# A change to a kernel

A Trainium2 kernel in raw Bass. Each change is traced through the code before it is run; then its result is given, and at the end why.

## The inputs

From the reference program:

~~~python
D_MODEL = 1024
BATCH = 1
SEQ = 512
DEPTH = 1
GRID_W = 64
MEM_LEN = 256
HEAD_DIM = 64
NA_HEADS = 8
NA_WIDTH = NA_HEADS * HEAD_DIM
CONV_WIDTH = D_MODEL - NA_WIDTH
MIX_WIDTH = NA_WIDTH + CONV_WIDTH
CONV_K = 3
NA_WIN_ROWS = 8
NA_WIN_COLS = 16
MEM_HEADS = 4
MEM_HEAD_DIM = 128
MEM_WIDTH = MEM_HEADS * MEM_HEAD_DIM
N_EXPERTS = 16
EC_CAPACITY_FACTOR = 2
EXPERT_FF = 2048
LN_EPS = 1e-5
DN_ALPHA = (2 * DEPTH) ** 0.25
DN_BETA = (8 * DEPTH) ** -0.25
kernel_name = "hybrid_na2d_shortconv_memxattn_ecmoe"
_drawn_inputs = setup_inputs
def setup_inputs(seed: int = 0) -> dict:
    key = jax.random.key(seed)
    ks = jax.random.split(key, 20)
    nrm = lambda k, shape, scale: jax.random.normal(k, shape, jnp.float32) * scale
    L = DEPTH
    return {
        "x": nrm(ks[0], (BATCH, SEQ, D_MODEL), 1.0),
        "mem": nrm(ks[1], (BATCH, MEM_LEN, D_MODEL), 1.0),
        "w_in": nrm(ks[2], (L, D_MODEL, 3 * NA_WIDTH + 3 * CONV_WIDTH), D_MODEL ** -0.5),
        "na_rpb": nrm(ks[3], (L, NA_HEADS, 2 * NA_WIN_ROWS - 1, 2 * NA_WIN_COLS - 1), 0.1),
        "conv_w": nrm(ks[4], (L, CONV_K, CONV_WIDTH), CONV_K ** -0.5),
        "w_mix_out": nrm(ks[5], (L, MIX_WIDTH, D_MODEL), MIX_WIDTH ** -0.5 * DN_BETA),
        "ln1_g": 1.0 + nrm(ks[6], (L, D_MODEL), 0.02),
        "ln1_b": nrm(ks[7], (L, D_MODEL), 0.02),
        "w_mem_q": nrm(ks[8], (L, D_MODEL, MEM_WIDTH), D_MODEL ** -0.5),
        "w_mem_k": nrm(ks[9], (L, D_MODEL, MEM_WIDTH), D_MODEL ** -0.5),
        "w_mem_v": nrm(ks[10], (L, D_MODEL, MEM_WIDTH), D_MODEL ** -0.5),
        "w_mem_out": nrm(ks[11], (L, MEM_WIDTH, D_MODEL), MEM_WIDTH ** -0.5 * DN_BETA),
        "ln2_g": 1.0 + nrm(ks[12], (L, D_MODEL), 0.02),
        "ln2_b": nrm(ks[13], (L, D_MODEL), 0.02),
        "w_router": nrm(ks[14], (L, D_MODEL, N_EXPERTS), D_MODEL ** -0.5),
        "w_exp_gate": nrm(ks[15], (L, N_EXPERTS, D_MODEL, EXPERT_FF), D_MODEL ** -0.5),
        "w_exp_up": nrm(ks[16], (L, N_EXPERTS, D_MODEL, EXPERT_FF), D_MODEL ** -0.5),
        "w_exp_down": nrm(ks[17], (L, N_EXPERTS, EXPERT_FF, D_MODEL), EXPERT_FF ** -0.5 * DN_BETA),
        "ln3_g": 1.0 + nrm(ks[18], (L, D_MODEL), 0.02),
        "ln3_b": nrm(ks[19], (L, D_MODEL), 0.02),
    }
def setup_inputs(seed=0):
    import zlib
    import numpy as np
    out = dict(_drawn_inputs(seed))
    spreads = {}
    factors = {'na_rpb': 8.0,
     'ln1_b': 2.804,
     'ln3_g': 24.741,
     'ln3_b': 24.153,
     'ln2_g': 2.678,
     'ln2_b': 3.719}
    for name, (base, spread) in spreads.items():
        noise = np.random.default_rng([zlib.crc32(name.encode()), seed]).standard_normal(out[name].shape)
        drawn = base * np.exp(spread * noise) if base else spread * noise
        out[name] = __import__('jax').numpy.asarray(drawn.astype(out[name].dtype))
    for name, factor in factors.items():
        out[name] = (out[name] * factor).astype(out[name].dtype)
    return out
~~~

## The kernel

This version passes the check below. Parts that the changes do not touch are left out, as marked.

~~~python
from contextlib import ExitStack
import concourse.bass as bass
import numpy as np
from concourse import mybir
F32 = mybir.dt.float32
F32R = mybir.dt.float32r
ALU = mybir.AluOpType
ACT = mybir.ActivationFunctionType
AX = mybir.AxisListType.X
P = 128
D, S, M = 1024, 512, 256
KT, TT, MT = D // P, S // P, M // P
# ... lines 13 to 19 stand in the diff
ALPHA = float(2 ** 0.25)
EPS = 1e-5
FMIN = float(np.finfo(np.float32).min)
SLOT = 4096
SLOTS = 8
FIRST = 3
EXTRA = 8
# ... lines 27 to 37 stand in the diff
    c[:, C_ID:C_ID + P] = i[:, None] == i[None, :]
# ... lines 39 to 66 stand in the diff
OUT_SLOT = ((1, 2), (4, 5))
MQ_GROUPS = 4
# ... lines 69 to 75 stand in the diff
            return ctx.enter_context(nc.sbuf_tensor(name, [P, *shape], F32))
        def sem(name):
            return ctx.enter_context(nc.semaphore(name))
        ring = sb("ring", SLOTS * SLOT)
        res = sb("res", TT, D)
        xT = sb("xT", KT, S)
        yt = sb("yt", SLOT)
        work = sb("work", 6 * 512)
        kv = sb("kv", 2048)
        ln = sb("ln", 2, D)
        cst = sb("cst", C_N)
        cw = sb("cw", 3, 4)
        wr = sb("wr", KT, E)
        stat = sb("stat", 96)
        def parts(name, tensor, at, *shape):
            return nc.alloc_sbuf_tensor_at(name, [P, *shape], F32R, offset=nc.lookup_mloc(tensor).addr + 4 * at)
        x_hi = parts("x_hi", xT, 0, KT, S)
        x_lo = parts("x_lo", ring, 3 * SLOT, KT, S)
        piece = parts("piece", ring, 2 * SLOT, 2, 2, KT, P)
        y_hi = parts("y_hi", yt, 0, KT, S)
        y_lo = parts("y_lo", ring, 6 * SLOT, KT, S)
        out_w = [[parts(f"out_w{n}{a}", ring, OUT_SLOT[n][a] * SLOT, 2, 4, 512) for a in range(2)] for n in range(2)]
        mq_w = [parts("mq_hi", ring, 7 * SLOT, KT, 512), parts("mq_lo", ring, 0, KT, 512)]
        o_hi = parts("o_hi", yt, 2048, MH, S)
# ... lines 100 to 112 stand in the diff
        pr = [work[:, 1024 + 512 * b:1536 + 512 * b].rearrange("p (j n) -> p j n", j=2) for b in range(2)]
        prT = [work[:, 2048 + 512 * b:2560 + 512 * b].rearrange("p (j n) -> p j n", j=4) for b in range(2)]
        kmT = kv[:, 0:1024].rearrange("p (h m) -> p h m", h=MH)
        vm = kv[:, 1024:2048].rearrange("p (a n) -> p a n", a=MT)
        ident = cst[:, C_ID:C_ID + P]
# ... lines 118 to 130 left out
        afft, chosen, top8 = work[0:E, 0:512], work[0:E, 512:1024], work[0:E, 1024:1032]
        nmax = [stat[:, 2 * b:2 * b + 2] for b in range(2)]
        ssum = [stat[:, 4 + 2 * b:6 + 2 * b] for b in range(2)]
# ... lines 134 to 145 left out
        junk = work[:, 0:D]
        lmax = stat[:, 32:36]
        lsum = stat[:, 36:40]
        lrec = stat[:, 40:44]
# ... lines 150 to 164 stand in the diff
        mo_hi_split, mo_lo_split, mem_hi = sem("mo_hi_split"), sem("mo_lo_split"), sem("mem_hi")
        att_hi, conv_gated, conv_hi, x1_hi = (sem(n) for n in ("att_hi", "conv_gated", "conv_hi", "x1_hi"))
        exp_in = [sem(f"exp_in{s}") for s in range(SLOTS)]
        extra_in = [sem(f"extra_in{n}") for n in range(EXTRAS)]
        half_in, y_started = sem("half_in"), sem("y_started")
        exp_used = sem("exp_used")
        turned = sem("turned")
        turn_kept = [sem(f"turn_kept{b}") for b in range(2)]
# ... lines 173 to 182 stand in the diff
        logits_done, lmaxed, lexped, aff_ready, chosen_ready, ranked = (
            sem(n) for n in ("logits_done", "lmaxed", "lexped", "aff_ready", "chosen_ready", "ranked"))
        half_picked, picked, mixed, mix_kept = (sem(n) for n in ("half_picked", "picked", "mixed", "mix_kept"))
# ... lines 186 to 200 stand in the diff
            n, k = g // 4, OUT_K[g % 4]
            raw = pre_chunk(CH_OUT + n)[:, k:k + 2, :]
# ... lines 203 to 209 stand in the diff
            if first and j == EXTRA:
                return xT[:, :, :].rearrange("p k t -> p (k t)").rearrange("p (k n) -> p k n", k=4)
            s = exp_slot(j, first)
            return ring[:, s * SLOT:(s + 1) * SLOT].rearrange("p (k n) -> p k n", k=4)
# ... lines 214 to 222 left out
        def exp_src(pair, j):
            e, n = 2 * pair + j // CPE, j % CPE
            if n < 8:
                g, w, k = n // 4, (wg_v, wu_v)[n % 2], 4 * (n % 4 // 2)
# ... lines 227 to 241 stand in the diff
                    for h, semaphore in enumerate((half_in, landed)):
                        sp.dma_start(exp_chunk(j, first)[:, 2 * h:2 * h + 2], exp_src(pair, j)[:, 2 * h:2 * h + 2])\
# ... lines 244 to 254 stand in the diff
            load_pre(CH_MK)
            sp.wait_ge(lo_split, 8)
            load_pre(CH_MV)
            sp.wait_ge(lo_split, 12)
            load_pre(5)
            sp.wait_ge(projected, PJ_MV)
            load_pre(6)
            sp.wait_ge(projected, PJ_C)
            load_pre(7)
# ... lines 264 to 269 stand in the diff
            load_pre(CH_MO)
            sp.wait_ge(mq_lo_split, MQ_GROUPS)
            load_exp(0)
            load_exp(1)
            sp.wait_ge(mo_lo_split, MO_GROUPS)
            load_exp(2)
            sp.wait_ge(projected, PJ_MO)
            for m in range(3, 6):
                load_exp(m)
            sp.wait_ge(projected, PJ_MO + 8)
# ... lines 280 to 301 left out
        def _(pool):
# ... lines 303 to 323 left out
            for n in range(3 * TT):
# ... lines 325 to 333 left out
                for g in range(2 * n, min(2 * n + 2, MQ_GROUPS)):
                    k = slice(2 * g, 2 * g + 2)
                    pool.wait_ge(mq_hi_split, g + 1)
                    nc.gpsimd.tensor_tensor(mq_w[1][:, k, :], pre_chunk(CH_MQ)[:, k, :], mq_w[0][:, k, :].bitcast(F32),
                                            ALU.subtract).then_inc(mq_lo_split, 1)
                if n == TT - 1:
                    for h in range(MO_GROUPS):
                        pool.wait_ge(mo_hi_split, h + 1)
                        nc.gpsimd.tensor_tensor(mo_w[1][:, h, :], pre_chunk(CH_MO)[:, h, :],
                                                mo_w[0][:, h, :].bitcast(F32), ALU.subtract).then_inc(mo_lo_split, 1)
        @block.scalar
        def _(act):
            def load_ln(g, b):
# ... lines 347 to 375 stand in the diff
                nc.scalar.activation(dst, pt[n % 2][:, :].rearrange("p (a b) -> p a b", a=4), ACT.Copy)\
                    .then_inc(turn_kept[n % 2], 1)
# ... lines 378 to 426 stand in the diff
            for u in range(NU):
                act.wait_ge(maxed, u + 1)
                if u >= 2:
# ... lines 430 to 436 stand in the diff
                    if n < PJ_MV:
                        keep_proj(n, kmT[:, n - PJ_MK, :], M)
                    elif n < PJ_C:
                        keep_proj(n, vm[:, n - PJ_MV, :])
                    elif n < PJ_H:
                        keep_proj(n, uT[:, n - PJ_C, :])
                    elif n >= PJ_B:
                        act.wait_ge(conv_gated, n - PJ_B + 1)
                        nc.scalar.activation(y_hi[:, 4 + n - PJ_B, :], pj[n % 2][:, :], ACT.Copy).then_inc(conv_hi, 1)
# ... lines 446 to 548 left out
        def _(pe):
            def turn(n, blocks):
                if n >= 2:
                    pe.wait_ge(turn_kept[n % 2], n // 2)
                for a, (src, rows, cols) in enumerate(blocks):
                    mm = nc.tensor.transpose(pt[n % 2][0:cols, a * P:a * P + rows], src, ident[0:rows, 0:rows])
                mm.then_inc(turned, 1)
            def project(n, k, lhs, rhs, width=512):
                if n >= 2:
                    pe.wait_ge(proj_kept[n % 2], n // 2)
                for c in range(k):
                    mm = nc.tensor.matmul(pj[n % 2][:, 0:width], lhs(c), rhs(c), start=c == 0, stop=c == k - 1)
                mm.then_inc(projected, 1)
            def from_x(p):
                n = PIECE_PJ[p]
                hi, lo = piece[:, p % 2, 0], piece[:, p % 2, 1]
                if n >= 2:
# ... lines 566 to 573 stand in the diff
                    mm = nc.tensor.matmul(pj[n % 2][:, :], lo[:, k, :], x_hi[:, k, :], start=False, stop=k == KT - 1)
                mm.then_inc(projected, 1)
# ... lines 576 to 611 stand in the diff
                    t = n - PJ_MV
                    if t == 0:
                        chunk_in(pe, CH_MV)
                    project(n, KT, lambda k: memT[:, k, P * t:P * t + P], lambda k: pre_chunk(CH_MV)[:, k, :])
            def na_scores(u):
                hp, g = divmod(u, 4)
                if u == 0:
# ... lines 619 to 637 stand in the diff
                    for a in range(2):
                        v = vp[:, (g + a) % 4, NAD * (2 * hp + j):NAD * (2 * hp + j) + NAD]
                        mm = nc.tensor.matmul(pv[hp % 2][64 * j:64 * j + 64, P * g:P * g + P], v,
                                              prT[u % 2][:, 2 * j + a, :], start=a == 0, stop=a == 1)
                mm.then_inc(pv_done, 1)
            def turn_probs(n, b, ready):
                pe.wait_ge(probs_ready, ready)
                turn(n, [(pr[b][:, j, P * a:P * a + P], P, P) for j in range(2) for a in range(2)])
            for u in range(NU):
# ... lines 647 to 652 stand in the diff
            na_pv(NU - 1)
            def mix_out(t):
                for c in range(2):
                    n = PJ_OUT + 2 * t + c
                    pe.wait_ge(proj_kept[n % 2], n // 2)
# ... lines 658 to 704 left out
            def mem_scores(v):
                t, hp = divmod(v, 2)
                n = PJ_MQ + 4 * (t // 2) + 3
# ... lines 708 to 714 stand in the diff
                    h = 2 * hp + j
                    mm = nc.tensor.matmul(ps[v % 2][:, M * j:M * j + M], cq[:, h, P * t:P * t + P], kmT[:, h, :],
                                          start=True, stop=True)
                mm.then_inc(scored, 1)
            def mem_pv(v):
                t, hp = divmod(v, 2)
                n = TN_MP + v
                pe.wait_ge(turn_kept[n % 2], n // 2 + 1)
                pe.wait_ge(att_kept[v % 2], 2 + v // 2)
                for j in range(2):
                    for a in range(2):
                        mm = nc.tensor.matmul(pv[v % 2][:, P * j:P * j + P], vm[:, a, P * (2 * hp + j):P * (2 * hp + j) + P],
# ... lines 727 to 795 left out
            def pair(i, first):
# ... lines 797 to 848 left out
                for c in range(2 * TT):
# ... lines 850 to 853 left out
                    mm = nc.tensor.matmul(pv[(c + 1) % 2][:, :], scat[:, t, :], ye[:, 512 * n:512 * n + 512],
# ... lines 855 to 860 left out
        def _(dve):
            links = [0]
            def link(ins):
                links[0] += 1
                ins.then_inc(vec, 1)
                dve.wait_ge(vec, links[0])
            def keep_turn(n, dst):
# ... lines 868 to 892 stand in the diff
                link(nc.vector.reciprocal(rsum[b], ssum[b]))
                for j in range(2):
                    last = nc.vector.tensor_scalar(pr[b][:, j, :], pr[b][:, j, :], rsum[b][:, j:j + 1], None, ALU.mult)
                last.then_inc(probs_ready, 1)
# ... lines 897 to 929 stand in the diff
                        m = n - PJ_H
                        dve.wait_ge(projected, n + 1)
                        dve.wait_ge(proj_kept[(PJ_C + m) % 2], (PJ_C + m) // 2 + 1)
                        nc.vector.tensor_tensor(uT[:, m, :], pj[n % 2][:, :], uT[:, m, :], ALU.mult)\
                            .then_inc(proj_kept[n % 2], 1)
                    elif n >= PJ_B:
                        dve.wait_ge(projected, n + 1)
# ... lines 937 to 965 left out
            def add_half(first, t, a):
# ... lines 967 to 969 left out
                nc.vector.scalar_tensor_tensor(r, r, ALPHA, pj[n % 2][:, :], ALU.mult, ALU.add)\
                    .then_inc(proj_kept[n % 2], 1)
                dve.wait_ge(proj_kept[n % 2], n // 2 + 1)
                link(nc.vector.bn_stats(bn[:, a, :], r))
            def x1_low(t):
                for a in range(2):
                    n = TN_X1 + 2 * t + a
                    dve.wait_ge(x1_hi, 2 * t + a + 1)
                    nc.vector.tensor_tensor(y_lo[:, 4 * a:4 * a + 4, P * t:P * t + P],
# ... lines 979 to 984 stand in the diff
                norm(res, t, t)
                if t:
                    x1_low(t - 1)
            x1_low(TT - 1)
            def mem_max(v):
                b = v % 2
                dve.wait_ge(scored, NU + v + 1)
                dve.wait_ge(exped, 2 * (NU + v - 1))
                link(nc.vector.tensor_reduce(nmax[b], ps[b][:, :].rearrange("p (j n) -> p j n", j=2), AX, ALU.max, negate=True))
                nc.vector.tensor_scalar(nmax[b], nmax[b], float(P) ** -0.5, None, ALU.mult).then_inc(maxed, 1)
            mem_max(0)
            mem_max(1)
            def mem_low(v):
                t, hp = divmod(v, 2)
# ... lines 999 to 1029 left out
            nc.vector.tensor_tensor(aff, lg, per_tile(lmax), ALU.subtract).then_inc(lmaxed, 1)
            dve.wait_ge(lexped, 1)
            link(nc.vector.tensor_reduce(lsum, aff, AX, ALU.add))
            link(nc.vector.reciprocal(lrec, lsum))
            nc.vector.tensor_tensor(aff, aff, per_tile(lrec), ALU.mult).then_inc(aff_ready, 1)
            dve.wait_ge(aff_ready, 1)
# ... lines 1036 to 1047 stand in the diff
            dve.wait_ge(ranked, 1)
            dve.wait_ge(turn_kept[TN_MASK % 2], TN_MASK // 2 + 1)
            link(nc.vector.tensor_tensor(rank.rearrange("p i t e -> p t i e"),
# ... lines 1051 to 1083 left out
            for t in range(TT):
                row, n = y_acc[:, t, :], 2 * TT + t
                if t >= STAT_TILES:
                    for a in range(2):
                        last = nc.vector.bn_stats(bn[:, a, :], y_acc[:, t, 512 * a:512 * a + 512])
# ... lines 1089 to 1095 left out
                else:
                    dve.wait_ge(summed, 3 * t + 3)
                    dve.wait_ge(ln_in, 32 * 3)
                    nc.vector.scalar_tensor_tensor(row, row, minus_mean(t), ln[:, 0, :], ALU.add, ALU.mult)\
                        .then_inc(gained, 1)
                if t >= SCALED_TILES:
# ... lines 1102 to 1118 stand in the diff
    arrays["shape_consts"] = shape_constants()
    args.append(nc.dram_tensor("shape_consts", [P, C_N], F32, kind="ExternalInput").ap())
# ... lines 1121 to 1124 stand in the diff
~~~

## The check

Each version is built for the chip and then run in the instruction-level simulator with its race detector on. The run must end, and the outputs must be finite and agree with the reference within bounds. A version can fail by a data race, a semaphore race, a deadlock, NaN or inf, wrong values, a read of memory that it has not written, or a refusal by the build. The simulator fills memory that was never written with NaN and refuses most reads of bytes that still belong to an earlier tile.

## Change 1, to the kernel above

~~~diff
--- before.py
+++ after.py
@@ -13,7 +13,6 @@
 GRID_W, ROWS = 64, S // 64
 NAH, NAD = 8, 64
 WIN_C = 16
-RPB_R, RPB_C = 15, 31
 MH = 4
 E, CAP, FF = 16, 64, 2048
 PAIRS = E // 2
@@ -27,11 +26,8 @@
 EXTRAS = 2
 CPE = 12
 CPP = 2 * CPE
-RPB_N = NAH * RPB_R * RPB_C
-RPB_PAD = 8
-BSEG = 256
-C_ID, C_TRI, C_ONE, C_RANK, C_MASK = 0, 128, 256, 384, 448
-C_N = C_MASK + 3 * 2 * 16
+C_ID, C_TRI, C_ONE, C_RANK = 0, 128, 256, 384
+C_N = C_RANK + CAP
 def shape_constants():
     c = np.zeros((P, C_N), np.float32)
     i = np.arange(P)
@@ -39,28 +35,19 @@
     c[:, C_TRI:C_TRI + P] = i[:, None] <= i[None, :]
     c[:, C_ONE:C_ONE + P] = 1
     c[:, C_RANK:C_RANK + CAP] = np.arange(1, CAP + 1)
-    x = np.arange(16)
-    cols = [np.where(x < 8, x, 48 + x)] + [16 * n - 8 + x for n in (1, 2, 3)]
-    for kind, g in enumerate((0, 1, 3)):
-        col = 16 * g + i % 16
-        start = np.clip(col - WIN_C // 2, 0, GRID_W - WIN_C)
-        for a in range(2):
-            key = cols[(g + a) % 4]
-            ok = (key[None, :] >= start[:, None]) & (key[None, :] < start[:, None] + WIN_C)
-            c[:, C_MASK + (2 * kind + a) * 16:][:, :16] = np.where(ok, 0, FMIN)
     return c
 KIND = (0, 1, 1, 2)
-BIAS_AT = ((8, 16), (0, 16), (0, 8))
-PJ_MK, PJ_MV, PJ_C, PJ_H, PJ_B, PJ_OUT, PJ_MQ, PJ_MO = 12, 16, 18, 22, 26, 30, 38, 46
-TN_MEM, TN_V, TN_NA, TN_X1, TN_MP, TN_X2, TN_AFF, TN_MASK = 0, 4, 8, 24, 32, 40, 48, 49
+PJ_MK, PJ_MV, PJ_C, PJ_H, PJ_B, PJ_OUT, PJ_MQ, PJ_MO = 8, 12, 14, 18, 22, 26, 34, 42
+TN_NA, TN_X1, TN_MP, TN_X2, TN_AFF, TN_MASK = 0, 16, 24, 32, 40, 41
 NU = 16
 MU = 8
-FILL = [[12, 13], [14, 15], [16], [17]] + [[n] for n in range(PJ_C, PJ_OUT)]
+FILL = [[PJ_MK, PJ_MK + 1], [PJ_MK + 2, PJ_MK + 3], [PJ_MV], [PJ_MV + 1]] + [[n] for n in range(PJ_C, PJ_OUT)]
 CH_MK, CH_MV, CH_OUT, CH_MQ, CH_MO = 3, 4, 8, 10, 11
 PRE_SLOT = (0, 1, 7, 0, 1, 7, 0, 1, 7, 0, 3, 5)
 PIECES = 24
 PIECE_CHUNK = [c for c in (0, 1, 2, 5, 6, 7) for _ in range(4)]
-PIECE_PJ = list(range(12)) + list(range(PJ_C, PJ_OUT))
+V_PIECES = range(8, 12)
+PIECE_PJ = list(range(8)) + [None for _ in V_PIECES] + list(range(PJ_C, PJ_OUT))
 OUT_K = (4, 6, 0, 2)
 OUT_ORDER = [(k + 4) % KT for k in range(KT)]
 POOL_GROUPS, DVE_GROUPS = (0, 1, 4, 5), (2, 3, 6, 7)
@@ -69,7 +56,7 @@
 MO_GROUPS = MH
 STAT_TILES, SCALED_TILES = 3, 2
 MIX = 3 + 8
-def build(nc, x, mem, w_in, na_rpb, conv_w, w_mix_out, ln1_g, ln1_b, w_mem_q, w_mem_k, w_mem_v, w_mem_out,
+def build(nc, x, x_turned, mem_turned, dense, na_bias, conv_w, ln1_g, ln1_b,
           ln2_g, ln2_b, w_router, w_gate, w_up, w_down, ln3_g, ln3_b, consts, out):
     with ExitStack() as ctx:
         def sb(name, *shape):
@@ -100,13 +87,16 @@
         o_lo = parts("o_lo", xT, 0, MH, S)
         mo_w = [parts("mo_hi", ring, SLOT, MH, D), parts("mo_lo", ring, 2 * SLOT, MH, D)]
         na = ring[:, 4 * SLOT:]
-        qz = na[:, 0:4096].rearrange("p (h t) -> p h t", h=NAH)
+        qT = na[:, 0:2048].rearrange("p (h t) -> p h t", h=4)
         kT = na[:, 4096:6144].rearrange("p (h t) -> p h t", h=4)
         vp = na[:, 6144:8192].rearrange("p (a n) -> p a n", a=4)
         memT = na[:, 8192:10240].rearrange("p (k m) -> p k m", k=KT)
         uT = na[:, 10240:12288].rearrange("p (m t) -> p m t", m=4)
-        mem_tok = yt[:, 0:2048].rearrange("p (t d) -> p t d", t=MT)
-        rpb_win = ln[:, :, :].rearrange("p a d -> p (a d)").rearrange("p (h n) -> p h n", h=NAH)
+        x_raw = na[:, 4096:8192].rearrange("p (k t) -> p k t", k=KT)
+        bias_room = [res[:, :, :].rearrange("p t d -> p (t d)"), ln[:, :, :].rearrange("p a d -> p (a d)")]
+        bias = [bias_room[0][:, 2048 * n:2048 * n + 2048].rearrange("p (h n) -> p h n", h=NAH) for n in range(2)]
+        bias.append(bias_room[1].rearrange("p (h n) -> p h n", h=NAH))
+        edge_x = [parts(f"edge_x{n}", yt, 1024 * n, KT, P) for n in range(2)]
         taps_out = yt[:, 2048:4096].rearrange("p (m t) -> p m t", m=4)
         cq = yt[:, 0:2048].rearrange("p (h t) -> p h t", h=MH)
         sc = [work[:, 512 * b:512 * b + 512].rearrange("p (j n) -> p j n", j=2) for b in range(2)]
@@ -150,15 +140,16 @@
         bank = [ctx.enter_context(nc.psum_tensor(f"bank{n}", [P, 512], F32)) for n in range(8)]
         pj, ps, pt, pv = bank[0:2], bank[2:4], bank[4:6], bank[6:8]
         px = pt + pv
-        rpb_pad = nc.dram_tensor("rpb_pad", [RPB_N + 2 * RPB_PAD], F32, kind="Internal").ap()
-        x_in = [sem(f"x_in{t}") for t in range(TT)]
+        x_in = [sem(f"x_in{a}") for a in range(4)]
+        res_in = sem("res_in")
         q_in = [sem(f"q_in{m}") for m in range(4)]
-        ident_in, mem_in, cst_in, small_in = (sem(n) for n in ("ident_in", "mem_in", "cst_in", "small_in"))
+        mem_in, cst_in, small_in = (sem(n) for n in ("mem_in", "cst_in", "small_in"))
         half_set = sem("half_set")
-        rpb_padded, rpb_in = sem("rpb_padded"), sem("rpb_in")
         ln_in = sem("ln_in")
         pre_in = {s: sem(f"pre_in{s}") for s in sorted(set(PRE_SLOT))}
-        x_turned, x_hi_kept, x_lo_kept = (sem(n) for n in ("x_turned", "x_hi_kept", "x_lo_kept"))
+        x_hi_kept, x_lo_kept = sem("x_hi_kept"), sem("x_lo_kept")
+        edge_hi_kept, edge_lo_kept, bias_in = sem("edge_hi_kept"), sem("edge_lo_kept"), sem("bias_in")
+        v_used, v_kept_act, v_kept_dve = sem("v_used"), sem("v_kept_act"), sem("v_kept_dve")
         hi_split, lo_split = sem("hi_split"), sem("lo_split")
         out_hi, out_lo_pool, out_lo_dve = sem("out_hi"), sem("out_lo_pool"), sem("out_lo_dve")
         mq_hi_split, mq_lo_split = sem("mq_hi_split"), sem("mq_lo_split")
@@ -173,10 +164,9 @@
         projected = sem("projected")
         proj_kept = [sem(f"proj_kept{b}") for b in range(2)]
         scored = sem("scored")
-        scores_kept = [sem(f"scores_kept{b}") for b in range(2)]
         pv_done = sem("pv_done")
         att_kept = [sem(f"att_kept{b}") for b in range(2)]
-        zeroed, maxed, exped, probs_ready = (sem(n) for n in ("zeroed", "maxed", "exped", "probs_ready"))
+        maxed, exped, probs_ready = (sem(n) for n in ("maxed", "exped", "probs_ready"))
         var_ready, gained, rstd_ready, normed, scaled, shifted, summed = (
             sem(n) for n in ("var_ready", "gained", "rstd_ready", "normed", "scaled", "shifted", "summed"))
         vec = sem("vec")
@@ -186,15 +176,10 @@
         silu_done, hid_ready, hid_turned, hidT_kept, ye_kept = (
             sem(n) for n in ("silu_done", "hid_ready", "hid_turned", "hidT_kept", "ye_kept"))
         stored = sem("stored")
-        def cols512(w, n):
-            return w.rearrange("(k p) n -> p k n", p=P)[:, :, 512 * n:512 * n + 512]
-        win, wmo = w_in[0], w_mix_out[0]
-        pre_src = [cols512(win, 0), cols512(win, 1), cols512(win, 2), cols512(w_mem_k[0], 0), cols512(w_mem_v[0], 0),
-                   cols512(win, 4), cols512(win, 5), cols512(win, 3), cols512(wmo, 0), cols512(wmo, 1),
-                   cols512(w_mem_q[0], 0), w_mem_out[0].rearrange("(k p) n -> p k n", p=P)]
+        def pre_flat(c):
+            return ring[:, PRE_SLOT[c] * SLOT:(PRE_SLOT[c] + 1) * SLOT]
         def pre_chunk(c):
-            s = ring[:, PRE_SLOT[c] * SLOT:(PRE_SLOT[c] + 1) * SLOT]
-            return s.rearrange("p (k n) -> p k n", k=4 if c == CH_MO else KT)
+            return pre_flat(c).rearrange("p (k n) -> p k n", k=4 if c == CH_MO else KT)
         def chunk_in(eng, c):
             eng.wait_ge(pre_in[PRE_SLOT[c]], 16 * PRE_SLOT[1:c + 1].count(PRE_SLOT[c]))
         def out_group(g):
@@ -203,7 +188,13 @@
             w = out_w[n][0 if k >= 4 else 1]
             return raw, w[:, 0, k % 4:k % 4 + 2, :], w[:, 1, k % 4:k % 4 + 2, :]
         def raw_piece(p):
-            return pre_chunk(PIECE_CHUNK[p])[:, :, P * (p % 4):P * (p % 4) + P]
+            flat = pre_flat(PIECE_CHUNK[p])[:, 1024 * (p % 4):1024 * (p % 4) + 1024]
+            return flat.rearrange("p (k n) -> p k n", k=KT)
+        def piece_used(eng, p):
+            if p in V_PIECES:
+                eng.wait_ge(v_used, p - V_PIECES[0] + 1)
+            else:
+                eng.wait_ge(projected, PIECE_PJ[p] + 1)
         def exp_slot(j, first):
             return (j + FIRST - (0 if first and j < EXTRA else EXTRAS)) % SLOTS
         def exp_chunk(j, first):
@@ -227,15 +218,19 @@
                 return w[bass.ds(e, 1), :, k:k + 4, 1024 * g:1024 * g + 1024].rearrange("e p k f -> (e p) k f")
             k = 4 * (n - 8)
             return wd_v[bass.ds(e, 1), :, k:k + 4, :].rearrange("e p k d -> (e p) k d")
+        def edge_tokens(v):
+            return v.rearrange("p k (s t) -> p k s t", s=8)[:, :, 0:8:7, :]
         def key_tokens(v, a):
             if a == 0:
-                return v.rearrange("p (r g c) -> p r g c", r=ROWS, g=8)[:, :, 0:8:7, :]
-            return v.rearrange("p (r c) -> p r c", r=ROWS)[:, :, 16 * a - 8:16 * a + 8]
+                return v.rearrange("p (s t) -> p s t", s=8)[:, 0:8:7, :]
+            return v[:, P * a - 64:P * a + 64]
+        def key_x(part, k, a):
+            return (x_hi, x_lo)[part][:, k, P * a - 64:P * a + 64] if a else edge_x[part][:, k, :]
         block = ctx.enter_context(nc.Block())
         @block.sync
         def _(sp):
             def load_pre(c):
-                sp.dma_start(pre_chunk(c), pre_src[c]).then_inc(pre_in[PRE_SLOT[c]], 16)
+                sp.dma_start(pre_flat(c), dense[c]).then_inc(pre_in[PRE_SLOT[c]], 16)
             def load_exp(j, pair=0, first=True):
                 landed = extra_in[0] if first and j == EXTRA else exp_in[exp_slot(j, first)]
                 if j == CPP - 1:
@@ -244,11 +239,17 @@
                             .then_inc(semaphore, 16)
                     return
                 sp.dma_start(exp_chunk(j, first), exp_src(pair, j)).then_inc(landed, 16)
-            sp.dma_start(cst[:, 0:C_TRI], consts[:, 0:C_TRI]).then_inc(ident_in, 16)
-            for t in range(TT):
-                sp.dma_start(res[:, t, :], x[0, P * t:P * t + P, :]).then_inc(x_in[t], 16)
-            for m in range(4):
-                sp.dma_start(raw_piece(m), pre_src[0][:, :, P * m:P * m + P]).then_inc(q_in[m], 16)
+            def load_x(a):
+                sp.dma_start(x_raw[:, 2 * a:2 * a + 2, :], x_turned[:, 2 * a:2 * a + 2, :]).then_inc(x_in[a], 16)
+            def load_q(m):
+                sp.dma_start(raw_piece(m), dense[0, :, 1024 * m:1024 * m + 1024].rearrange("p (k n) -> p k n", k=KT))\
+                    .then_inc(q_in[m], 16)
+            load_x(0)
+            load_q(0)
+            for a in range(1, 4):
+                load_x(a)
+            for m in range(1, 4):
+                load_q(m)
             load_pre(1)
             load_pre(2)
             sp.wait_ge(lo_split, 4)
@@ -264,6 +265,8 @@
             for c, done in ((CH_OUT, 16), (CH_OUT + 1, 20)):
                 sp.wait_ge(lo_split, done)
                 load_pre(c)
+            sp.wait_ge(maxed, NU - 1)
+            sp.dma_start(res[:], x.rearrange("(t p) d -> p t d", p=P)).then_inc(res_in, 16)
             sp.wait_ge(projected, PJ_OUT)
             load_pre(CH_MQ)
             sp.wait_ge(projected, PJ_MQ)
@@ -347,29 +350,21 @@
                 act.dma_start(ln[:, 0, :], g.to_broadcast([P, D])).then_inc(ln_in, 16)
                 act.dma_start(ln[:, 1, :], b.to_broadcast([P, D])).then_inc(ln_in, 16)
             def load_small():
-                act.dma_start(mem_tok, mem[0].rearrange("(t p) d -> p t d", p=P)).then_inc(mem_in, 16)
-                act.dma_start(cst[:, C_TRI:], consts[:, C_TRI:]).then_inc(cst_in, 16)
-                flat = na_rpb[0].rearrange("h r c -> (h r c)")
-                act.dma_start(rpb_pad[RPB_PAD:RPB_PAD + RPB_N], flat).then_inc(rpb_padded, 16)
-                act.dma_start(rpb_pad[0:RPB_PAD], flat[0:RPB_PAD]).then_inc(rpb_padded, 16)
-                act.dma_start(rpb_pad[RPB_PAD + RPB_N:], flat[0:RPB_PAD]).then_inc(rpb_padded, 16)
+                act.dma_start(memT, mem_turned).then_inc(mem_in, 16)
+                act.dma_start(cst[:], consts).then_inc(cst_in, 16)
+                act.dma_start(bias_room[0], na_bias[:, 0:4096]).then_inc(bias_in, 16)
+                act.dma_start(bias_room[1], na_bias[:, 4096:6144]).then_inc(bias_in, 16)
                 with nc.allow_non_contiguous_dma(reason="a few per-channel scalars"):
                     for k in range(3):
                         act.dma_start(cw[:, k, :], conv_w[0, k].rearrange("(m p) -> p m", p=P)).then_inc(small_in, 16)
                 act.dma_start(wr[:], w_router[0].rearrange("(k p) e -> p k e", p=P)).then_inc(small_in, 16)
-            seg = (ROWS - 1) * RPB_C + 32
-            def load_bias():
-                act.wait_ge(rpb_padded, 48)
-                for r in range(ROWS):
-                    src = bass.AP(rpb_pad.tensor, RPB_C * r, [[1, 16], [RPB_R * RPB_C, NAH], [1, seg]])
-                    act.dma_start(rpb_win[16 * r:16 * r + 16, :, 0:seg], src).then_inc(rpb_in, 16)
             def split(p):
                 if p < 4:
                     act.wait_ge(q_in[p], 16)
                 else:
                     chunk_in(act, PIECE_CHUNK[p])
                 if p >= 2:
-                    act.wait_ge(projected, PIECE_PJ[p - 2] + 1)
+                    piece_used(act, p - 2)
                 nc.scalar.activation(piece[:, p % 2, 0, :, :], raw_piece(p), ACT.Copy).then_inc(hi_split, 1)
             def keep_turn(n, dst):
                 act.wait_ge(turned, n + 1)
@@ -378,49 +373,33 @@
             def keep_proj(n, dst, width=512):
                 act.wait_ge(projected, n + 1)
                 nc.scalar.activation(dst, pj[n % 2][:, 0:width], ACT.Copy).then_inc(proj_kept[n % 2], 1)
-            for n in range(2 * TT):
-                t, a = divmod(n, 2)
-                act.wait_ge(x_turned, n + 1)
-                nc.scalar.activation(x_hi[:, 4 * a:4 * a + 4, P * t:P * t + P],
-                                     px[n % 4][:, :].rearrange("p (a b) -> p a b", a=4), ACT.Copy).then_inc(x_hi_kept, 1)
+            def split_x(a):
+                k = slice(2 * a, 2 * a + 2)
+                act.wait_ge(x_in[a], 16)
+                nc.scalar.activation(x_hi[:, k, :], x_raw[:, k, :], ACT.Copy).then_inc(x_hi_kept, 1)
+            split_x(0)
             split(0)
+            for a in range(1, 4):
+                split_x(a)
             split(1)
+            nc.scalar.activation(edge_x[0].rearrange("p k (s t) -> p k s t", s=2), edge_tokens(x_raw), ACT.Copy)                .then_inc(edge_hi_kept, 1)
             load_small()
             for n in range(4):
                 split(n + 2)
-                if n == 0:
-                    act.wait_ge(zeroed, 1)
                 act.wait_ge(projected, n + 1)
-                for j in range(2):
-                    h = slice(64 * j, 64 * j + 64)
-                    last = nc.scalar.activation(qz[h, 2 * n + j, :].rearrange("p (g r c) -> p g r c", g=4, r=ROWS),
-                                                pj[n % 2][h, :].rearrange("p (r g c) -> p g r c", r=ROWS, g=4),
-                                                ACT.Copy, scale=NAD ** -0.5)
-                last.then_inc(proj_kept[n % 2], 1)
-            load_bias()
+                nc.scalar.activation(qT[:, n, :], pj[n % 2][:, :], ACT.Copy, scale=NAD ** -0.5)\
+                    .then_inc(proj_kept[n % 2], 1)
             for n in range(4, 8):
                 split(n + 2)
                 keep_proj(n, kT[:, n - 4, :])
-            for t in range(MT):
-                keep_turn(TN_MEM + 2 * t, memT[:, 0:4, P * t:P * t + P])
-            for m in range(4):
-                n = 8 + m
-                if m < 2:
-                    split(n + 2)
-                act.wait_ge(projected, n + 1)
-                src = pj[n % 2]
-                nc.scalar.activation(uT[:, m, 0:P].rearrange("p (r g c) -> p r g c", r=ROWS, g=2),
-                                     key_tokens(src[:, :], 0), ACT.Copy)
-                nc.scalar.activation(uT[:, m, P:S].rearrange("p (a r x) -> p a r x", a=3, r=ROWS),
-                                     src[:, :].rearrange("p (r c) -> p r c", r=ROWS)[:, :, 8:56]
-                                     .rearrange("p r (a x) -> p a r x", a=3), ACT.Copy).then_inc(proj_kept[n % 2], 1)
-            for m in range(4):
-                keep_turn(TN_V + m, vp[:, :, P * m:P * m + P])
+            split(10)
+            split(11)
+            act.wait_ge(v_used, 4)
+            for a in range(2):
+                nc.scalar.activation(vp[:, a, :], px[a][:, :], ACT.Copy).then_inc(v_kept_act, 1)
             def keep_att(hp):
                 act.wait_ge(pv_done, 4 * hp + 4)
-                nc.scalar.activation(y_hi[:, hp, :].rearrange("p (r g c) -> p g r c", r=ROWS, g=4),
-                                     pv[hp % 2][:, :].rearrange("p (g r c) -> p g r c", g=4, r=ROWS), ACT.Copy)\
-                    .then_inc(att_hi, 1)
+                nc.scalar.activation(y_hi[:, hp, :], pv[hp % 2][:, :], ACT.Copy).then_inc(att_hi, 1)
             def split_out(g):
                 raw, hi, _ = out_group(g)
                 nc.scalar.activation(hi, raw, ACT.Copy).then_inc(out_hi, 1)
@@ -430,7 +409,7 @@
                     act.wait_ge(turned, TN_NA + u - 1)
                 for j in range(2):
                     nc.scalar.activation(pr[u % 2][:, j, :], sc[u % 2][:, j, :], ACT.Exp, bias=nmax[u % 2][:, j:j + 1],
-                                         accum_out=ssum[u % 2][:, j:j + 1]).then_inc(exped, 1)
+                                         scale=-1.0, accum_out=ssum[u % 2][:, j:j + 1]).then_inc(exped, 1)
                 if 4 <= u < NU - 2:
                     split(10 + u)
                 for n in FILL[u]:
@@ -566,8 +545,12 @@
                     pe.wait_ge(proj_kept[n % 2], n // 2)
                 pe.wait_ge(hi_split, p + 1)
                 for k in range(KT):
+                    if p == 0 and k % 2 == 0:
+                        pe.wait_ge(x_hi_kept, k // 2 + 1)
                     nc.tensor.matmul(pj[n % 2][:, :], hi[:, k, :], x_hi[:, k, :], start=k == 0, stop=False)
                 for k in range(KT):
+                    if p == 0 and k % 2 == 0:
+                        pe.wait_ge(x_lo_kept, k // 2 + 1)
                     nc.tensor.matmul(pj[n % 2][:, :], hi[:, k, :], x_lo[:, k, :], start=False, stop=False)
                 pe.wait_ge(lo_split, p + 1)
                 for k in range(KT):
@@ -576,36 +559,35 @@
             def turns_kept(n):
                 for b in range(2):
                     pe.wait_ge(turn_kept[b], n // 2 + 1)
-            pe.wait_ge(ident_in, 16)
-            for t in range(TT):
-                pe.wait_ge(x_in[t], 16)
-                for a in range(2):
-                    n = 2 * t + a
-                    if n >= 4:
-                        pe.wait_ge(x_lo_kept, n - 3)
-                    for k in range(4):
-                        mm = nc.tensor.transpose(px[n % 4][:, P * k:P * k + P],
-                                                 res[:, t, P * (4 * a + k):P * (4 * a + k) + P], ident)
-                    mm.then_inc(x_turned, 1)
-            pe.wait_ge(x_lo_kept, 2 * TT)
+            def v_from_x(p):
+                hi, lo = (piece[:, p % 2, h].rearrange("p k n -> p (k n)").rearrange("p (k n) -> p k n", k=2)
+                          for h in range(2))
+                k0 = 2 * (p - V_PIECES[0])
+                if k0 == 0:
+                    pe.wait_ge(edge_hi_kept, 1)
+                    pe.wait_ge(edge_lo_kept, 1)
+                pe.wait_ge(hi_split, p + 1)
+                for j in range(2):
+                    for a in range(4):
+                        nc.tensor.matmul(px[a][:, :], key_x(0, k0 + j, a), hi[:, j, :], start=k0 + j == 0, stop=False)
+                        nc.tensor.matmul(px[a][:, :], key_x(1, k0 + j, a), hi[:, j, :], start=False, stop=False)
+                pe.wait_ge(lo_split, p + 1)
+                for j in range(2):
+                    for a in range(4):
+                        mm = nc.tensor.matmul(px[a][:, :], key_x(0, k0 + j, a), lo[:, j, :],
+                                              start=False, stop=k0 + j == KT - 1)
+                mm.then_inc(v_used, 1)
             for p in range(8):
                 from_x(p)
-            pe.wait_ge(mem_in, 16)
-            for t in range(MT):
-                for a in range(2):
-                    turn(TN_MEM + 2 * t + a, [(mem_tok[:, t, P * k:P * k + P], P, P) for k in range(4 * a, 4 * a + 4)])
-            for p in range(8, 12):
-                from_x(p)
-            for m in range(4):
-                pe.wait_ge(proj_kept[m % 2], (8 + m) // 2 + 1)
-                turn(TN_V + m, [(uT[:, m, P * a:P * a + P], P, P) for a in range(4)])
+            for p in V_PIECES:
+                v_from_x(p)
             def filler(n):
                 if n >= PJ_C:
                     from_x(12 + n - PJ_C)
                 elif n < PJ_MV:
                     m = n - PJ_MK
                     if m == 0:
-                        turns_kept(TN_MEM + 3)
+                        pe.wait_ge(mem_in, 16)
                         chunk_in(pe, CH_MK)
                     project(n, KT, lambda k: pre_chunk(CH_MK)[:, k, P * m:P * m + P], lambda k: memT[:, k, :], M)
                 else:
@@ -619,19 +601,18 @@
                     for b in range(2):
                         pe.wait_ge(proj_kept[b], 4)
                 if u >= 2:
-                    pe.wait_ge(scores_kept[u % 2], u // 2)
-                for j in range(2):
-                    q = qz[:, 2 * hp + j, P * g:P * g + P]
-                    for a in range(2):
-                        mm = nc.tensor.matmul(ps[u % 2][:, M * j + P * a:M * j + P * a + P], q,
-                                              key_tokens(kT[:, hp, :], (g + a) % 4), start=True, stop=True)
+                    pe.wait_ge(maxed, u - 1)
+                for a in range(2):
+                    for j in range(2):
+                        h = slice(64 * j, 64 * j + 64)
+                        at = M * (u % 2) + P * a
+                        mm = nc.tensor.matmul(ps[j][:, at:at + P], qT[h, hp, P * g:P * g + P],
+                                              key_tokens(kT[h, hp, :], (g + a) % 4), start=True, stop=True)
                 mm.then_inc(scored, 1)
             def na_pv(u):
                 hp, g = divmod(u, 4)
                 n = TN_NA + u
                 pe.wait_ge(turn_kept[n % 2], n // 2 + 1)
-                if u == 0:
-                    turns_kept(TN_V + 3)
                 if g == 0 and hp >= 2:
                     pe.wait_ge(att_kept[hp % 2], hp // 2)
                 for j in range(2):
@@ -647,6 +628,10 @@
                 na_scores(u)
                 for n in FILL[u]:
                     filler(n)
+                if u == 0:
+                    pe.wait_ge(cst_in, 16)
+                    pe.wait_ge(v_kept_act, 2)
+                    pe.wait_ge(v_kept_dve, 2)
                 turn_probs(TN_NA + u, u % 2, u + 1)
                 if u:
                     na_pv(u - 1)
@@ -708,7 +693,7 @@
                 for b in range(2):
                     pe.wait_ge(proj_kept[b], n // 2 + 1)
                 if v < 2:
-                    pe.wait_ge(scores_kept[v % 2], NU // 2)
+                    pe.wait_ge(maxed, NU)
                 else:
                     pe.wait_ge(exped, 2 * (NU + v - 1))
                 for j in range(2):
@@ -868,25 +853,14 @@
                 dve.wait_ge(turned, n + 1)
                 nc.vector.tensor_copy(dst, pt[n % 2][:, :].rearrange("p (a b) -> p a b", a=4))\
                     .then_inc(turn_kept[n % 2], 1)
-            nc.vector.memset(qz, 0.0).then_inc(zeroed, 1)
-            for n in range(2 * TT):
-                t, a = divmod(n, 2)
-                hi = x_hi[:, 4 * a:4 * a + 4, P * t:P * t + P].bitcast(F32)
-                dve.wait_ge(x_hi_kept, n + 1)
-                nc.vector.tensor_tensor(x_lo[:, 4 * a:4 * a + 4, P * t:P * t + P],
-                                        px[n % 4][:, :].rearrange("p (a b) -> p a b", a=4), hi, ALU.subtract)\
+            for a in range(4):
+                k = slice(2 * a, 2 * a + 2)
+                dve.wait_ge(x_hi_kept, a + 1)
+                nc.vector.tensor_tensor(x_lo[:, k, :], x_raw[:, k, :], x_hi[:, k, :].bitcast(F32), ALU.subtract)\
                     .then_inc(x_lo_kept, 1)
-            for t in range(MT):
-                keep_turn(TN_MEM + 2 * t + 1, memT[:, 4:8, P * t:P * t + P])
-            def window(u, a):
-                hp, g = divmod(u, 4)
-                v = rpb_win[:, 2 * hp, (ROWS - 1) * RPB_C + 31 - BIAS_AT[KIND[g]][a]:]
-                return bass.AP(v.tensor, v.offset, [list(v.ap[0]), [BSEG, 2], [-RPB_C, ROWS], [-1, 16]])
-            def col_mask(u, a):
-                v = cst[:, C_MASK + 32 * KIND[u % 4] + 16 * a:]
-                return bass.AP(v.tensor, v.offset, [list(v.ap[0]), [0, 2], [0, ROWS], [1, 16]])
-            def by_chunk(v, a):
-                return v.rearrange("p (j a r x) -> p j a r x", j=2, a=2, r=ROWS)[:, :, a]
+            dve.wait_ge(edge_hi_kept, 1)
+            nc.vector.tensor_tensor(edge_x[1].rearrange("p k (s t) -> p k s t", s=2), edge_tokens(x_raw),
+                                    edge_x[0].rearrange("p k (s t) -> p k s t", s=2).bitcast(F32), ALU.subtract)                .then_inc(edge_lo_kept, 1)
             def normalise(u):
                 b = u % 2
                 dve.wait_ge(exped, 2 * (u + 1))
@@ -897,33 +871,32 @@
             def taps(m):
                 y, u = taps_out[:, m, :], uT[:, m, :]
                 dve.wait_ge(proj_kept[(PJ_H + m) % 2], (PJ_H + m) // 2 + 1)
+                def add(to, of, tap):
+                    return nc.vector.scalar_tensor_tensor(y[:, to], u[:, of], cw[:, tap, m:m + 1], y[:, to], ALU.mult, ALU.add)
                 link(nc.vector.tensor_scalar(y, u, cw[:, 1, m:m + 1], None, ALU.mult))
-                link(nc.vector.scalar_tensor_tensor(y[:, 1:S], u[:, 0:S - 1], cw[:, 0, m:m + 1], y[:, 1:S], ALU.mult, ALU.add))
-                link(nc.vector.scalar_tensor_tensor(y[:, 0:S - 1], u[:, 1:S], cw[:, 2, m:m + 1], y[:, 0:S - 1], ALU.mult, ALU.add))
+                add(slice(1, 8), slice(S - 8, S - 1), 0)
+                link(add(slice(8, S), slice(0, S - 8), 0))
+                add(slice(S - 8, S - 1), slice(1, 8), 2)
+                link(add(slice(0, S - 8), slice(8, S), 2))
             def att_low(hp):
-                def grid(v):
-                    return v.rearrange("p (r g c) -> p g r c", r=ROWS, g=4)
                 dve.wait_ge(att_hi, hp + 1)
-                src = pv[hp % 2][:, :].rearrange("p (g r c) -> p g r c", g=4, r=ROWS)
-                nc.vector.tensor_tensor(grid(y_lo[:, hp, :]), src, grid(y_hi[:, hp, :].bitcast(F32)), ALU.subtract)\
+                nc.vector.tensor_tensor(y_lo[:, hp, :], pv[hp % 2][:, :], y_hi[:, hp, :].bitcast(F32), ALU.subtract)\
                     .then_inc(att_kept[hp % 2], 1)
+            dve.wait_ge(v_used, 4)
+            for a in range(2, 4):
+                nc.vector.tensor_copy(vp[:, a, :], px[a][:, :]).then_inc(v_kept_dve, 1)
             dve.wait_ge(small_in, 64)
-            dve.wait_ge(rpb_in, 16 * ROWS)
-            dve.wait_ge(cst_in, 16)
+            dve.wait_ge(bias_in, 32)
             for u in range(NU):
                 b = u % 2
                 dve.wait_ge(scored, u + 1)
                 if u >= 2:
                     dve.wait_ge(exped, 2 * (u - 1))
-                flat = sc[b].rearrange("p j n -> p (j n)")
-                for a in range(2):
-                    last = nc.vector.tensor_tensor(by_chunk(flat, a), by_chunk(ps[b][:, :], a), window(u, a), ALU.add)
-                last.then_inc(scores_kept[b], 1)
-                dve.wait_ge(scores_kept[b], u // 2 + 1)
-                for a in range(2):
-                    last = nc.vector.tensor_tensor(by_chunk(flat, a), by_chunk(flat, a), col_mask(u, a), ALU.add)
-                link(last)
-                nc.vector.tensor_reduce(nmax[b], sc[b], AX, ALU.max, negate=True).then_inc(maxed, 1)
+                for j in range(2):
+                    last = nc.vector.tensor_tensor_reduce(sc[b][:, j, :], ps[j][:, M * b:M * b + M],
+                                                          bias[KIND[u % 4]][:, 2 * (u // 4) + j, :], -1.0, -FMIN, ALU.add,
+                                                          ALU.min, nmax[b][:, j:j + 1])
+                last.then_inc(maxed, 1)
                 normalise(u)
                 for n in FILL[u]:
                     if PJ_H <= n < PJ_B:
@@ -979,6 +952,7 @@
                                             pt[n % 2][:, :].rearrange("p (a b) -> p a b", a=4),
                                             x_hi[:, 4 * a:4 * a + 4, P * t:P * t + P].bitcast(F32), ALU.subtract)\
                         .then_inc(turn_kept[n % 2], 1)
+            dve.wait_ge(res_in, 16)
             for t in range(TT):
                 for a in range(2):
                     add_half(PJ_OUT, t, a)
@@ -1036,12 +1010,16 @@
             nc.vector.tensor_copy(gate.rearrange("p i t e -> p t i e"), aff.rearrange("p t (i e) -> p t i e", e=2))\
                 .then_inc(mix_kept, 1)
             dve.wait_ge(turned, TN_AFF + 1)
-            nc.vector.tensor_copy(afft, pt[TN_AFF % 2][0:E, :]).then_inc(turn_kept[TN_AFF % 2], 1)
+            def by_token(v):
+                return v.rearrange("p (r c) -> p r c", r=ROWS)
+            def turned_tokens(v):
+                return v.rearrange("p (c r) -> p r c", r=ROWS)
+            nc.vector.tensor_copy(by_token(afft), turned_tokens(pt[TN_AFF % 2][0:E, :])).then_inc(turn_kept[TN_AFF % 2], 1)
             dve.wait_ge(turn_kept[TN_AFF % 2], TN_AFF // 2 + 1)
             for _ in range(CAP // 8):
                 link(nc.vector.max(top8, afft))
                 link(nc.vector.match_replace(afft, top8, afft, -1.0))
-            nc.vector.tensor_scalar(chosen, afft, 0.0, None, ALU.is_lt).then_inc(chosen_ready, 1)
+            nc.vector.tensor_scalar(turned_tokens(chosen), by_token(afft), 0.0, None, ALU.is_lt).then_inc(chosen_ready, 1)
             dve.wait_ge(turned, TN_MASK + 1)
             nc.vector.tensor_copy(mask_tok, pt[TN_MASK % 2][:, :].rearrange("p (t n) -> p t n", t=TT)[:, :, 0:E])\
                 .then_inc(turn_kept[TN_MASK % 2], 1)
@@ -1102,17 +1080,50 @@
                     dve.wait_ge(gained, n + 1)
                     dve.wait_ge(rstd_ready, n + 1)
                     nc.vector.scalar_tensor_tensor(row, row, rstd(t), ln[:, 1, :], ALU.mult, ALU.add).then_inc(normed, 1)
-_INS = ["x", "mem", "w_in", "na_rpb", "conv_w", "w_mix_out", "ln1_g", "ln1_b", "w_mem_q", "w_mem_k", "w_mem_v",
-        "w_mem_out", "ln2_g", "ln2_b", "w_router", "w_exp_gate", "w_exp_up", "w_exp_down", "ln3_g", "ln3_b"]
+_INS = ["x", "x_turned", "mem_turned", "dense", "na_bias", "conv_w", "ln1_g", "ln1_b", "ln2_g", "ln2_b", "w_router", "w_exp_gate", "w_exp_up", "w_exp_down", "ln3_g", "ln3_b"]
+def by_column(x):
+    return x.reshape(ROWS, GRID_W, D).transpose(1, 0, 2).reshape(S, D)
+def bias_table(rpb):
+    i = np.arange(P)
+    x = np.arange(16)
+    cols = [np.where(x < 8, x, 48 + x)] + [16 * n - 8 + x for n in (1, 2, 3)]
+    out = np.empty((P, 3, NAH, 2, 16, ROWS), np.float32)
+    dr = np.arange(ROWS)[None, None, :] - (i % 8)[:, None, None] + ROWS - 1
+    for kind, g in enumerate((0, 1, 3)):
+        col = (16 * g + i // 8)[:, None, None]
+        start = np.clip(col - WIN_C // 2, 0, GRID_W - WIN_C)
+        for a in range(2):
+            key = cols[(g + a) % 4][None, :, None]
+            dc = np.clip(key - col, 1 - WIN_C, WIN_C - 1) + WIN_C - 1
+            ok = (key >= start) & (key < start + WIN_C)
+            for h in range(NAH):
+                out[:, kind, h, a] = np.where(ok, rpb[h][dr, dc], np.float32(FMIN))
+    return out.reshape(P, 3 * NAH * 2 * 16 * ROWS)
+def by_row(w):
+    return w.reshape(-1, P, w.shape[1]).transpose(1, 0, 2)
+def dense_chunks(w_in, w_out, w_q, w_k, w_v, w_o):
+    def pieces(w):
+        return by_row(w).reshape(P, KT, 4, P).transpose(0, 2, 1, 3)
+    blocks = [w_in[:, 512 * n:512 * n + 512] for n in range(6)]
+    chunks = [pieces(blocks[0]), pieces(blocks[1]), by_row(blocks[2]), by_row(w_k), by_row(w_v), pieces(blocks[4]),
+              pieces(blocks[5]), pieces(blocks[3]), by_row(w_out[:, 0:512]), by_row(w_out[:, 512:1024]), by_row(w_q),
+              by_row(w_o)]
+    return np.stack([c.reshape(P, SLOT) for c in chunks])
 def kernel(**inputs):
     import concourse.bacc as bacc
     from concourse.bass_utils import run_bass_kernel_spmd
     nc = bacc.Bacc("TRN2", target_bir_lowering=False, num_devices=1)
     arrays, args = {}, []
+    laid = {
+        "x": by_column(np.asarray(inputs["x"])[0]),
+        "x_turned": by_row(by_column(np.asarray(inputs["x"])[0]).T),
+        "na_bias": bias_table(np.asarray(inputs["na_rpb"])[0]),
+        "mem_turned": by_row(np.asarray(inputs["mem"])[0].T),
+        "dense": dense_chunks(*(np.asarray(inputs[w])[0] for w in ("w_in", "w_mix_out", "w_mem_q", "w_mem_k",
+                                                                   "w_mem_v", "w_mem_out"))),
+    }
     for name in _INS:
-        a = inputs[name]
-        if name == "na_rpb":
-            a = np.flip(np.asarray(a), (2, 3))
+        a = laid[name] if name in laid else inputs[name]
         a = np.ascontiguousarray(a)
         arrays[f"in_{name}"] = a
         args.append(nc.dram_tensor(f"in_{name}", a.shape, F32, kind="ExternalInput").ap())
@@ -1121,4 +1132,4 @@
     args.append(nc.dram_tensor("out_0", [1, S, D], F32, kind="ExternalOutput").ap())
     build(nc, *args)
     r = run_bass_kernel_spmd(nc, [arrays], core_ids=[0])
-    return r.results[0]["out_0"]
+    return r.results[0]["out_0"].reshape(1, GRID_W, ROWS, D).transpose(0, 2, 1, 3).reshape(1, S, D)
~~~

### Trace

1. The hunks in order.
- Constants: mask columns are dropped from `cst`, PJ_* fall by 4, TN_* fall by 8, and `PIECE_PJ` gets four None entries.
- Buffers: `qz` becomes `qT` (slot 4). `x_raw` takes `na` 4096:8192 (slot 5). `bias` lies in `res` and `ln`, `edge_x` in `yt` 0:2048.
- Semaphores: `edge_hi_kept`, `edge_lo_kept`, `bias_in`, `v_used`, `v_kept_*` and `res_in` are new; `zeroed`, `scores_kept`, `x_turned` and `rpb_*` go.
- Sync: x arrives turned into `x_raw`; pieces come from `dense`; `res` loads late.
- Scalar: splits x, makes the edge high part, keeps `qT`, `kT` and `vp`.
- Tensor: `v_from_x` accumulates in four banks `px`; scores put head j in bank `ps[j]`, with half u%2.
- Vector: x low parts, edge low part, fused bias and minimum, new taps, and reordering for the expert choice.
- Host: column-major tokens, the bias table, and the inverse order on the output.

2. PSUM for scores. `ps[j][:, at:at + P]` with `at = M * (u % 2) + P * a` puts units u and u+1 in the same banks. Can PE write unit 1 while DVE reads unit 0? The Trainium skill's PSUM page calls two engines in one bank and quadrant a collision even at disjoint columns. After `na_scores(0)` PE runs `turn_probs(..., u + 1)`, waiting for `probs_ready` 1. DVE gives that after its unit 0 reduction, so `na_scores(1)` comes later. Unit 7 waits for 8 before unit 8 begins, and unit 14 for 15 before unit 15. The bank sharing is ordered. Heads j=0 and j=1 are different row tiles (partitions 0:64 and 64:128), but they write different banks.

3. Scores arithmetic. DVE computes -(score + bias), reduced by min from +FMAX, so `nmax` is -max. ACT computes exp(-sc + nmax) = exp(s - max). A masked entry is near -FMAX and rounds to a finite value, so exp gives 0. One input is in PSUM and one in SBUF, which is legal.

4. V accumulation. Each of four `px` banks starts at `k0 + j == 0` and stops at k=7. The groups are in separate banks. `v_used` reaches 4, ACT copies banks 0 and 1, and DVE copies 2 and 3. PE waits `v_kept_act` 2 and `v_kept_dve` 2 before unit 0's turn in `pt`; `pv` is first written at u=1. The first turns n=0 and 1 need no earlier keep. Closed.

5. Counts. PJ_MK=8 waits `proj_kept[0]` for 4, supplied by n=0,2,4,6. PJ_C=14 waits 7 after 8, 10 and 12. TN_X1=16 keeps its parity. Pieces 10 and 11 wait `v_used` through `piece_used(8)` at piece 10 and `piece_used(9)` at piece 11, giving 1 and 2; piece 12 waits 3. These agree.

6. Bias room. `res` holds kinds 0 and 1, `ln` holds kind 2. SP reloads `res` at `maxed` 15, after units 0 to 14. Unit 15 has g=3, kind 2, in `ln`. `bias_in` 32 covers both loads, and `res_in` is awaited before `add_half`. No conflict here.

7. Taps. In column-major order a horizontal neighbour is 8 away; the row seam joins 504..510 to 1..7. Forward: `slice(1, 8)` takes `slice(S - 8, S - 1)`. Backward is the mirror. The seam add and the main add write disjoint columns, and the link on the later DVE instruction, with the engine's strict FIFO, covers both.

8. Slot 5. `x_raw` is `na[:, 4096:8192]`; `kT` is `na[:, 4096:6144]`, `vp` is `na[:, 6144:8192]`. Readers of `x_raw`: ACT `split_x`, DVE `x_lo`, ACT edge high, DVE edge low:
`dve.wait_ge(edge_hi_kept, 1)` then `tensor_tensor(edge_x[1]..., edge_tokens(x_raw), ...).then_inc(edge_lo_kept, 1)`.
The first overwriter is ACT at n=4: `split(6)`, then `keep_proj(4, kT[:, 0, :])`, on columns 4096:4608, which is `x_raw` k=0. The edge low read takes tokens 0:64 and 448:512 of that very k.

9. Does anything make the n=4 write follow the edge low read? `keep_proj(4)` waits `projected` 5. PE gives it after `from_x(0)` to `from_x(4)`. `from_x(0)` waits `x_hi_kept` up to 4 and `x_lo_kept` up to 4. The fourth `x_lo_kept` is attached to the DVE instruction before the edge subtraction, so it does not cover it. The other waits are `hi_split` and `lo_split` 5 and `proj_kept`, which ACT and the Pool splits feed. `edge_lo_kept` is first awaited in `v_from_x(8)`, after `from_x(7)`.

10. Could another path carry it, including the left-out Pool lines? DVE signals nothing after the edge subtraction except `edge_lo_kept` itself, then stops at `v_used` 4. The semaphore is new, so the unchanged left-out lines cannot name it. `split(6)` waits `projected` 5 and the chunk load, which SP issues before its first wait. None of these includes the DVE read. ACT's own edge high read precedes its write in its FIFO, but that says nothing about DVE. The `kT` writes for n=4 to 7 on k 0 to 3 are therefore all unordered with the DVE read. `vp` is safe: `v_used` 4 follows PE's wait on `edge_lo_kept`.

11. Neighbours. `edge_x` in `yt` is overwritten by `y_hi` only after `pv_done`, long after `v_used`. `memT` in slot 6 has no earlier occupant, and `mem_in` guards its first matmul. The token reordering of `afft` and `chosen` is a matched pair, and the output is reshaped back on the host.

12. Weighing: the numbers, counts and bank sharing hold. The fault met first is the write-after-read on slot 5 between DVE's edge low subtraction and ACT's `kT` copy. It is missing on every schedule as an ordering edge, although in time the read would usually finish well before the fifth projection. The forecast is that the race detector reports a data race there.

Verdict before the run: it fails with a data race (chance of passing: 12 in 100).

### Result

The version failed with a data race.

~~~text
RaceCondition: Single-core race (core 0)
WRITE(ring) without proper synchronization with prior op READ(ring) which is DVE instruction #5, but this WRITE is only synchronized with DVE instructions through #4.
Prior Instruction I-3381 : DVE TensorTensor wait:S[edge_hi_kept]>=1 out=[dt.float32r@edge_x1_65_set:[[1024, 128], [1, 1024]]] in=[dt.float32@ring_set+20480:[[32768, 128], [512, 8], [448, 2], [1, 64]], dt.float32@edge_x0_64_set:[[1024, 128], [1, 1024]]] op=AluOpType.subtract  update:S[edge_lo_kept]++1
Current Instruction I-479 : ACT Activation wait:S[projected]>=5 out=[dt.float32@ring_set+20480:[[32768, 128], [1, 512]]] in=[dt.float32@bank0_set:[[512, 128], [1, 512]], 0, 1, 0] func=ActivationFunctionType.Copy  update:S[proj_kept0]++1
~~~

## Trying a fix

Steps 8 to 10 found this. The prior DVE READ updates `edge_lo_kept`; the current ACT WRITE at ring+20480 is `keep_proj(4)`, waiting only `projected` 5. DVE instruction #4 is the fourth `x_lo_kept` subtraction. ACT must wait for `edge_lo_kept` before its first `kT` copy.

~~~diff
--- before.py
+++ after.py
@@ -390,4 +390,5 @@
                 nc.scalar.activation(qT[:, n, :], pj[n % 2][:, :], ACT.Copy, scale=NAD ** -0.5)\
                     .then_inc(proj_kept[n % 2], 1)
+            act.wait_ge(edge_lo_kept, 1)
             for n in range(4, 8):
                 split(n + 2)
~~~

The wait places all four `kT` copies after DVE's last read of `x_raw`. It cannot deadlock: that DVE read needs only the x splits and `edge_hi_kept`, both issued earlier by ACT. No count changes, since nothing else increments `edge_lo_kept`. The `vp` copies already follow `v_used` 4. The remaining risk is a later fault hidden by this early stop, in the late `res` load, the taps or the token reordering; the printed waits there hold, so passing is likely. Chance of passing: 88 in 100.

The patched version passed the check.

The run confirms that the reported race is gone and that nothing it hid fails the check; the patched version was not run on a chip. The patch cures the fault and undoes no part of the change. The wait stands before `split(6)`, though only the `kT` copy needs it. The printed code shows no other place to mend.

## Why change 1 failed

The deciding rule comes from the message and from the Trainium skill's architecture overview: engines run in parallel, and only semaphores order them. Before the change x was transposed from `res` through `px`, so no x data lay under `kT` and no such wait was needed.

A chip has no such order either, so a late read would put projected keys into the low edge part and spoil v. How often that would happen is not known, since the version was not run on a chip.

The trace in hindsight. The forecast before the change was run was right. Steps 8 to 10 decided it, and they name the exact pair of the message. Step 10 reasons about left-out Pool lines. It argues from the newness of `edge_lo_kept`, and the message, which shows order only through #4, agrees with this. Step 6's "No conflict here" for `ln` rests in part on left-out lines that reload it. The patched version's pass settles for the checker the doubts on shared score banks, the bias in `res` and `ln`, the counts, the taps and the reordering. It settles none of them for a chip.

To carry over. When a buffer is reused and one more reader is added after the reads whose semaphore the overwriter's wait chain carries, check that the chain includes the new reader's own increment or, on an in-order engine such as DVE, that of a later compute instruction or an explicit drain. A signal from the instruction just before it on the same engine does not cover it.
